# A change to a kernel

A Trainium2 kernel in raw Bass. Each change is traced through the code before it is run; then its result is given, and at the end why.

## The inputs

From the reference program:

~~~python
D_MODEL = 1024
BATCH = 1
SEQ = 1024
DEPTH = 1
DEC_BATCH = 8
DEC_SEQ = 1
PAST_LEN = 8192
PAGE_SIZE = 128
N_MEM = 256
CHUNK = 64
CONV_W = 4
EPS = 1e-6
GDN_HEADS = 8
GDN_DK = 128
GDN_DV = 128
GDN_QK = GDN_HEADS * GDN_DK
GDN_V = GDN_HEADS * GDN_DV
GDN_CONV_CH = 2 * GDN_QK + GDN_V
SSM_DINNER = 2 * D_MODEL
SSM_HEADDIM = 64
SSM_HEADS = SSM_DINNER // SSM_HEADDIM
SSM_GROUPS = 8
SSM_DSTATE = 128
SSM_BC = SSM_GROUPS * SSM_DSTATE
SSM_CONV_CH = SSM_DINNER + 2 * SSM_BC
X_HEADS = 4
X_HEADDIM = D_MODEL // X_HEADS
D_FF = 4 * D_MODEL
IN_SPLITS = (GDN_CONV_CH, GDN_V, GDN_HEADS, GDN_HEADS, SSM_DINNER, SSM_CONV_CH, SSM_HEADS, D_MODEL, D_MODEL)
IN_COLS = GDN_CONV_CH + GDN_V + 2 * GDN_HEADS + SSM_DINNER + SSM_CONV_CH + SSM_HEADS + 2 * D_MODEL
kernel_name = "hybrid_gdn_ssd_memxattn_step"
~~~

The reference program's inputs, by name, type and shape:

~~~text
x_prompt: float32 [1, 1024, 1024]
x_sample: float32 [8, 1, 1024]
mem_prompt: float32 [1, 256, 1024]
state_gdn_conv: float32 [1, 8, 3, 3072]
state_gdn: float32 [1, 8, 8, 128, 128]
state_ssm_conv: float32 [1, 8, 3, 4096]
state_ssm: float32 [1, 8, 32, 64, 128]
cache_mem_k: float32 [1, 8, 256, 4, 256]
cache_mem_v: float32 [1, 8, 256, 4, 256]
g_mix: float32 [1, 1024]
w_in: float32 [1, 1024, 12336]
gdn_conv_w: float32 [1, 4, 3072]
gdn_A_log: float32 [1, 8]
gdn_dt_bias: float32 [1, 8]
gdn_norm_w: float32 [1, 128]
w_gdn_up: float32 [1, 1024, 1024]
ssm_conv_w: float32 [1, 4, 4096]
ssm_conv_b: float32 [1, 4096]
ssm_dt_bias: float32 [1, 32]
ssm_A_log: float32 [1, 32]
ssm_D: float32 [1, 32]
ssm_norm_w: float32 [1, 2048]
w_ssm_up: float32 [1, 2048, 1024]
w_out: float32 [1, 1024, 1024]
g_mem: float32 [1, 1024]
w_mk: float32 [1, 1024, 1024]
w_mv: float32 [1, 1024, 1024]
g_x: float32 [1, 1024]
w_cq: float32 [1, 1024, 1024]
w_co: float32 [1, 1024, 1024]
g_ff: float32 [1, 1024]
w_ff_up: float32 [1, 1024, 4096]
w_ff_down: float32 [1, 4096, 1024]
g_final: float32 [1024]
~~~

## The kernel

This version passes the check below. Parts that the changes do not touch are left out, as marked.

~~~python
from contextlib import ExitStack
import concourse.bass as bass
from concourse import mybir
F32 = mybir.dt.float32
F32R = mybir.dt.float32r
ALU = mybir.AluOpType
ACT = mybir.ActivationFunctionType
AX_X = mybir.AxisListType.X
P = 128
def wait(eng, sem, value):
    if isinstance(value, int) and value <= 0:
        return
    eng.wait_ge(sem, value)
class Banks:
    def __init__(self, base, names):
        self.base, self.place, self.per = dict(base), {}, {b: 0 for b in base}
        nxt, ring = 0, sorted(base)
        for name in names:
            if isinstance(name, tuple):
                name, bank = name
            else:
                bank = ring[nxt % len(ring)]
                nxt += 1
            self.place[name] = (bank, self.per[bank])
            self.per[bank] += 1
    def bank(self, name):
        return self.place[name][0]
    def before(self, name, it=0):
        b, n = self.place[name]
        return self.base[b] + it * self.per[b] + n
    def after(self, name, it=0):
        b, n = self.place[name]
        return it * self.per[b] + (self.base[b] + n + 1)
    def next_base(self, iterations=1):
        return {b: self.base[b] + iterations * self.per[b] for b in self.base}
def rounded(ap):
    return ap.bitcast(F32R)
class Lane:
    def __init__(self, eng, sem):
        self.eng, self.sem, self.n = eng, sem, 0
# ... lines 41 to 49 left out
    def restart(self):
        self.settle()
        self.eng.sem_clear(self.sem)
        self.n = 0
def hybrid_step(nc, io):
    x_prompt, x_sample, mem_prompt = io["x_prompt"], io["x_sample"], io["mem_prompt"]
    T, D = x_prompt.shape[1:]
    NB = x_sample.shape[0]
    NT = T + NB
    KT = D // P
    NC = T // P
    NG = 3
    GW = NT // NG
# ... lines 63 to 68 left out
    SG_N = 8
# ... lines 70 to 85 left out
    with ExitStack() as ctx:
# ... lines 87 to 90 left out
        def sem(name):
            return ctx.enter_context(nc.semaphore(name))
# ... lines 93 to 102 left out
        ones = sb("ones", P)
        triu = sb("triu", P)
        eps = sb("eps", 1)
        VT_N = 5 * KT + SDI // P + 1
        vt = sb("vt", VT_N)
# ... lines 108 to 122 left out
        xnv = xn[:, :].rearrange("p (k t) -> p k t", k=KT)
# ... lines 124 to 126 left out
        arena = sb("arena", AR)
        cut = [0]
        def carve(cols):
            a = cut[0]
            cut[0] += cols
            assert cut[0] <= AR, cut[0]
            return arena[:, a:a + cols]
        psum = ctx.enter_context(nc.psum_tensor("psum", [P, 8, 512], F32))
        slab_loaded = [sem(f"slab_loaded{i}") for i in range(2)]
        proj_full = sem("proj_full")
        proj_taken = sem("proj_taken")
        bank_full = {b: sem(f"bank_full{b}") for b in range(3, 8)}
        bank_taken = {b: sem(f"bank_taken{b}") for b in range(3, 8)}
        phase_done = sem("phase_done")
# ... lines 141 to 144 left out
        sq_ready = sem("sq_ready")
        rn_ready = sem("rn_ready")
        raw72_done, rows_ready, rx_ready, tab_exp = (sem(n) for n in ("raw72_done", "rows_ready", "rx_ready", "tab_exp"))
        dve_to_act, act_to_dve = sem("dve_to_act"), sem("act_to_dve")
# ... lines 149 to 161 left out
        sum_taken = sem("sum_taken")
# ... lines 163 to 173 left out
        x_used = sem("x_used")
        mem_loaded, mem_stored, copies_done, gfin_loaded = (
# ... lines 176 to 189 stand in the diff
        stored = sem("stored")
        w_in = io["w_in"][0].rearrange("(k p) c -> p k c", p=P)
        v_mix, v_mem, v_x, v_ff, v_fin, v_ssm = 0, KT, 2 * KT, 3 * KT, 4 * KT, 5 * KT
        v_gdn = v_ssm + SDI // P
        cut[0] = 0
# ... lines 195 to 216 left out
        cut[0] = 0
# ... lines 218 to 244 left out
        cut[0] = KT * NT
        tgate = [carve(NT) for _ in range(2)]
        mgst = [carve(NT) for _ in range(2)]
        cut[0] = 0
# ... lines 249 to 269 left out
        cut[0] = 0
        x1 = carve(KT * NT)
        x1v = x1.rearrange("p (k t) -> p k t", k=KT)
# ... lines 273 to 279 left out
        spare = table
        M_N, XH_N = io["cache_mem_k"].shape[2], io["cache_mem_k"].shape[3]
        MT, XD = M_N // P, D // XH_N
        assert MT == 2 and XD == 2 * P and KT * P == XH_N * XD and NB == 2 * XH_N
        x_scale = float(XD) ** -0.5
        cut[0] = KT * NT
        qT = carve(KT * NT)
        at_from = cut[0]
        carve(KT * NT)
        at = overlay("at", "arena", at_from, KT * NT)
        xlow = overlay("xlow", "xn", 0, KT * NT)
        xlowv = xlow.rearrange("p (k t) -> p k t", k=KT)
        atv = at.rearrange("p (k t) -> p k t", k=KT)
        KTm = carve(KT * M_N)
# ... lines 294 to 305 stand in the diff
            at_[0] += n
            return buf[:, at_[0] - n:at_[0]]
        qtok = part(xn, cut2, D)
# ... lines 309 to 313 left out
        qrep = [spare(D), spare(D)]
        wparts = overlay("wparts", "tables", 0, 4 * KT * P)
        wh, wl = ([wparts[:, (2 * part_ + i) * KT * P:(2 * part_ + i + 1) * KT * P] for i in range(2)]
# ... lines 317 to 322 stand in the diff
        mx4, sm4, r4 = ([spare(1) for _ in range(2)] for _ in range(3))
        e4 = [spare(M_N) for _ in range(2)]
        cut[0] = KT * NT
        hA = carve(KT * NT)
        assert cut[0] == 2 * KT * NT
# ... lines 328 to 336 stand in the diff
                           + ["vt"] + [f"ct{i}" for i in range(4)]
# ... lines 338 to 363 left out
        ssm_plan = Banks(gdn_plan.next_base(GH_N), snames)
        SFILL = {"rw": 8, "tb": 8, "tx": 16, "cb": 24, "scan": 8, "fs": 8, "decode": 0, "norm": 16}
        SSTEPS = ["rw", "tb", "tx", "cb"] + [f"scan{c}" for c in range(NC)] + ["fs", "decode", "norm"]
        def sfills(step):
# ... lines 368 to 376 stand in the diff
        attn_plan = Banks(mem_plan.next_base(), anames)
        ff_plan = Banks(attn_plan.next_base(XH_N), ["fst", "fb0", "fb1", "fb2", "zst"]
# ... lines 379 to 381 left out
        W_UPB = W_SSM + 6 * SG_N
        W_OUT = W_UPB + 3 * KT
# ... lines 384 to 386 left out
        V_UPB = 3 * KT
        V_OUT = V_UPB + 3 * KT
        W_MK = W_OUT + KT
        W_MV = W_MK + KT
        W_CQ = W_MV + KT
        W_CO = W_CQ + KT
        W_FU = W_CO + KT
        FQ_N = FF // P // KT
        W_SPLIT = W_CQ
        A_MV = A_UPB + 3 * KT
        A_CQ = A_MV + KT
        A_END = A_CQ + 3 * KT
# ... lines 399 to 407 stand in the diff
        def cols(ap, c):
# ... lines 409 to 411 left out
        def spread(col, n=P):
            return col.unsqueeze(2).broadcast_to([col.shape[0], col.shape[1], n])
        def per_chunk(mat, n):
            return mat.unsqueeze(1).broadcast_to([mat.shape[0], n, mat.shape[1]])
        SETUP_ENDS = 5
        @block.sync
        def _(sp):
# ... lines 419 to 576 left out
            def square_slabs(base, w):
                wv = w.rearrange("(k p) c -> p k c", p=P)
                with sp.Fori(0, wv.shape[2] // P // 2) as pair:
                    j = pair * 2
                    for i in range(2):
                        load_slab(base, j, i, wv[:, :, bass.ds(j * P + i * P, P)])
# ... lines 583 to 589 stand in the diff
            sp.dma_start(io["p_mem_k"][0, 0].rearrange("(t p) h d -> p t (h d)", p=P), Ktok).then_inc(mem_stored, 16)
            def split_slab(base, it, k, src):
                n = base - W_SPLIT + k
                if isinstance(it, int) and it + n < 2:
                    sp.wait_ge(proj_full, 3 * (it + base + k - 1))
                else:
                    sp.wait_ge(w_split, it + (n - 1))
# ... lines 597 to 641 left out
        def _(pe):
            def hand(plan, name, it, mms):
                b = plan.bank(name)
                wait(pe, bank_taken[b], plan.before(name, it))
                for mm in mms(psum[:, b, :]):
                    last = mm
                last.then_inc(bank_full[b], 1)
            def taken(plan, name, it=0):
                pe.wait_ge(bank_taken[plan.bank(name)], plan.after(name, it))
            def stats(sq, n, bank, col=0, k=KT):
                for c in range(NC + 1):
                    a, z = token_range(c)
                    for i in range(k):
                        yield pe.matmul(bank[:, col + c:col + c + 1], sq[i][:, a:z], ones[:, 0:1],
                                        start=(i == 0), stop=(i == k - 1))
            def across(bank, rn, cs, at=0):
                for c in cs:
                    if c < NC:
                        yield pe.matmul(bank[:, (c % 4) * P:(c % 4 + 1) * P], rn(c).broadcast_to([P, P]), ident[:, :],
                                        start=True, stop=True)
                    else:
                        yield pe.matmul(bank[:, at:at + NB], rn(c).broadcast_to([P, P]), ident[:, P - NB:P],
                                        start=True, stop=True)
# ... lines 665 to 954 left out
            with pe.Fori(1, KT // 2) as pair:
                j = pair * 2
# ... lines 957 to 983 stand in the diff
                    for i in range(2):
                        pe.wait_ge(slab_loaded[(base + i) % 2], 8 * j + 16 * ((base + i) // 2 + 1))
                        pe.wait_ge(sem_, j + (count + i - 1))
                        for t in range(MT):
                            for k in range(KT):
                                mm = pe.matmul(psum[:, i, t * P:(t + 1) * P], mn[:, k, t * P:(t + 1) * P],
# ... lines 990 to 1016 stand in the diff
                            pe.matmul(out, w_hi, x_hi, start=(k == 0), stop=False)
# ... lines 1018 to 1032 stand in the diff
                                 ident[:, :]) for i in range(4)))
            G = attn_plan
            with pe.Fori(0, XH_N) as h:
# ... lines 1036 to 1045 left out
                for s in range(2):
# ... lines 1047 to 1066 left out
                    hand(G, f"os{s}", h, lambda bk, s=s: (
                        pe.matmul(bk[:, k:k + 1], vc[s][:, t, k * P:(k + 1) * P],
                                  pT8[s][:, t * XH_N + k // 2:t * XH_N + k // 2 + 1], start=(t == 0), stop=(t == MT - 1))
                        for k in range(KT) for t in range(MT)))
# ... lines 1071 to 1091 stand in the diff
                    hand(G, f"y{c}_{j}", 0, lambda bk, j=j, a=a, z=z: (
                        pe.transpose(cols(bk, i), x1v[:, 4 * j + i, a:z], ident[:, :]) for i in range(4)))
        @block.scalar
        def _(act):
            lane = Lane(act, act_step)
            def got(plan, name, it=0):
                b = plan.bank(name)
                act.wait_ge(bank_full[b], plan.after(name, it))
                return psum[:, b, :]
            def move(plan, name, it, dst, src, func=ACT.Copy, **kw):
                act.activation(dst, src(got(plan, name, it)), func, **kw).then_inc(bank_taken[plan.bank(name)], 1)
# ... lines 1103 to 1340 left out
            for s_ in (ssd_stored, stf_stored, yb_stored):
                act.wait_ge(s_, 32 * SG_N)
            act.wait_ge(srw_stored, 96 * SG_N)
            act.drain().then_inc(phase_done, 1)
            act.wait_ge(phase_done, 20)
            for i in range(2):
                merge_gate((0,), W_UPB + 3 * i, 0, 0, tgate2[i], (mg_ready, 0))
            with act.Fori(1, KT // 2) as pair:
# ... lines 1349 to 1382 stand in the diff
            with act.Fori(0, KT // 2) as pair:
                j = pair * 2
                for i in range(2):
                    for n in range(3):
                        act.wait_ge(proj_full, 3 * j + (3 * (W_CQ + i) + n + 1))
                        act.activation(qT[:, bass.ds(j * NT + (i * NT + n * GW), GW)], psum[:, n, 0:GW], ACT.Copy
                                       ).then_inc(proj_taken, 1)
# ... lines 1390 to 1392 left out
            with act.Fori(0, XH_N) as h:
                for s in range(2):
                    act.wait_ge(mx_ready, 2 * h + s + 1)
                    for i in range(2):
# ... lines 1397 to 1403 stand in the diff
                        move(G, f"qb{s}{i}", h, qrep[s][:, i * 512:(i + 1) * 512], lambda bk: bk)
                for s in range(2):
# ... lines 1406 to 1408 left out
                    move(G, f"st{s}", h, e4[s][0:XH_N, :], lambda bk: bk[0:XH_N, 0:M_N], ACT.Exp,
                         scale=x_scale, bias=mx4[s][0:XH_N, :], accum_out=sm4[s][0:XH_N, :])
                    for k in range(2):
                        act.activation(rounded(atB[:, bass.ds(h * 2 * NT + (k * NT + s * 512), 512)]),
                                       got(G, f"o{s}{k}", h), ACT.Copy).then_inc(ohi_ready, 1)
# ... lines 1414 to 1434 stand in the diff
            lane = Lane(dve, dve_step)
            def got(plan, name, it=0):
                b = plan.bank(name)
                dve.wait_ge(bank_full[b], plan.after(name, it))
                return psum[:, b, :]
            def give(plan, name, ins):
                ins.then_inc(bank_taken[plan.bank(name)], 1)
            def taken(plan, name, it=0):
                dve.wait_ge(bank_taken[plan.bank(name)], plan.after(name, it))
            def do(ins):
                lane.step(ins)
                lane.settle()
            def conv_step(y, x, col, i, bias, done):
# ... lines 1448 to 1454 left out
                ins = dve.scalar_tensor_tensor(out=y[:, T:NT], in0=col[:, i:24:3], scalar=col[:, 24 + i:25 + i],
# ... lines 1456 to 1647 left out
                give(G, "ks", dve.tensor_tensor(v8n, v8n, hs8[:, NB:2 * NB], ALU.mult))
# ... lines 1649 to 1726 left out
            def body(g, more):
# ... lines 1728 to 1835 left out
                for j, name in enumerate(("nb0", "nb1", "nb8")):
                    bk = got(G, name, g)
                    a, z = j * 512, min((j + 1) * 512, NT)
                    for q in range(2):
                        ins = dve.scalar_tensor_tensor(out=yT[q][:, a:z], in0=yT[q][:, a:z],
# ... lines 1841 to 1857 left out
            def mixed(j, i):
                m = mg[:, bass.ds(j * NT + i * NT, NT)]
                for n in range(3):
# ... lines 1861 to 1866 left out
                    dst = mg[:, bass.ds(j * NT + (i * NT + n * GW), GW)]
                    dve.tensor_tensor(dst, dst, tsum[:, c], ALU.add).then_inc(sum_taken, 1)
            mixed(0, 0)
            mixed(0, 1)
            with dve.Fori(1, KT // 2) as pair:
                j = pair * 2
                lane.restart()
# ... lines 1874 to 1930 stand in the diff
            lane.restart()
            with dve.Fori(0, XH_N) as h:
# ... lines 1933 to 1938 left out
                dve.tensor_copy(vh, Vtok[:, :, bass.ds(h * XD, XD)]).then_inc(vh_ready, 1)
                for s in range(2):
                    for i in range(2):
# ... lines 1942 to 1948 stand in the diff
                def key_products(s, t):
# ... lines 1950 to 1989 left out
                probs4(1)
# ... lines 1991 to 2022 stand in the diff
            for c in range(NC + 1):
# ... lines 2024 to 2031 left out
        def _(pool):
            lane = Lane(pool, pool_step)
            def do(ins):
                lane.step(ins)
                lane.settle()
# ... lines 2037 to 2103 left out
            def body(g):
# ... lines 2105 to 2107 left out
                for q in range(2):
                    sv = ssd[:, q * NB * P:(q + 1) * NB * P].rearrange("p (b n) -> p b n", b=NB)
                    ins = pool.tensor_tensor(sv, sv, spread(shx[:, 17 * q + NB:17 * q + 2 * NB]), ALU.mult)
                ins.then_inc(ssd_ready, 1)
            body(0)
            with pool.Fori(1, SG_N) as g:
# ... lines 2114 to 2132 stand in the diff
                pool.wait_ge(proj_full, 3 * it + 3 * (base + i - 1))
                waited()
                do(pool.tensor_scalar(rounded(wh[slot]), slab[slot][:, :], 1.0, None, ALU.mult))
                pool.tensor_tensor(rounded(wl[slot]), slab[slot][:, :], wh[slot], ALU.subtract).then_inc(w_split, 1)
            def split_all(base, first=0):
# ... lines 2138 to 2140 left out
                with pool.Fori(1, KT // 2) as pair:
                    j = pair * 2
# ... lines 2143 to 2149 stand in the diff
            with pool.Fori(0, XH_N) as h:
                for s in range(2):
# ... lines 2152 to 2157 left out
                    pool.wait_ge(bank_taken[G.bank(f"qb{s}1")], G.after(f"qb{s}1", h))
                    pool.tensor_tensor(kc[s][:, 1, :], kc[s][:, 1, :], qrep[s], ALU.mult).then_inc(kprod_ready, 1)
                lane.restart()
            pool.wait_ge(s8_ready, 2 * XH_N)
            pool.wait_ge(bank_full[G.bank("os1")], G.after("os1", XH_N - 1))
# ... lines 2163 to 2169 stand in the diff
INPUTS = ("x_prompt", "x_sample", "mem_prompt", "state_gdn_conv", "state_gdn", "state_ssm_conv", "state_ssm",
          "cache_mem_k", "cache_mem_v", "g_mix", "w_in", "gdn_conv_w", "gdn_A_log", "gdn_dt_bias", "gdn_norm_w",
# ... lines 2172 to 2184 left out
def kernel(**inputs):
# ... lines 2186 to 2190 left out
    for name in INPUTS:
        arrays[f"in_{name}_dram"] = a = np.ascontiguousarray(inputs[name])
        io[name] = nc.dram_tensor(f"in_{name}_dram", a.shape, mybir.dt.from_np(a.dtype), kind="ExternalInput").ap()
    outs = output_shapes(inputs)
    for i, (name, shape) in enumerate(outs.items()):
        io[name] = nc.dram_tensor(f"out_{i}_dram", shape, F32, kind="ExternalOutput").ap()
# ... lines 2197 to 2199 left out
~~~

## The check

Each version is built for the chip and then run in the instruction-level simulator with its race detector on. The run must end, and the outputs must be finite and agree with the reference within bounds. A version can fail by a data race, a semaphore race, a deadlock, NaN or inf, wrong values, a read of memory that it has not written, or a refusal by the build. The simulator fills memory that was never written with NaN and refuses most reads of bytes that still belong to an earlier tile. The race detector takes semaphore waits and drains, with what follows from them, as order. Queue order serves between TensorE's matmuls and transposes, except in the row-tile case below; on another engine it does not order a compute instruction's write after an earlier compute instruction's read, whatever the distance. It also counts as data races, when nothing orders them, two engines on one PSUM bank and 32-partition quadrant, reads included; two matmuls from different row tiles of one tiling mode into one bank and quadrant; and two Pool instructions in which different Q7 cores both read or both write the same 16 partitions, the cores being counted from each operand's start partition. A wait on an engine's compute instruction covers its earlier compute instructions. Most reads of SBUF or PSUM bytes last written under another tensor's name are refused, padding included.

## Change 1, to the kernel above

~~~diff
--- before.py
+++ after.py
@@ -176,14 +176,14 @@
             sem(n) for n in ("mem_loaded", "mem_stored", "copies_done", "gfin_loaded"))
         kc_loaded = [sem(f"kc_loaded{i}") for i in range(2)]
         vc_loaded = [sem(f"vc_loaded{i}") for i in range(2)]
+        xsq_ready, xacc_done, xh_ready, xl_ready = (sem(n) for n in ("xsq_ready", "xacc_done", "xh_ready", "xl_ready"))
+        xrn_ready, mrn_ready, mn_ready, q8s_ready, rnb_ready, hsq_ready = (
+            sem(n) for n in ("xrn_ready", "mrn_ready", "mn_ready", "q8s_ready", "rnb_ready", "hsq_ready"))
         q_ready, vh_ready, mx_ready, rs_ready, p_ready = (
             sem(n) for n in ("q_ready", "vh_ready", "mx_ready", "rs_ready", "p_ready"))
         kprod_ready, s8_ready, m4_ready, p4_ready = (
             sem(n) for n in ("kprod_ready", "s8_ready", "m4_ready", "p4_ready"))
         w_split = sem("w_split")
-        xt_ready = sem("xt_ready")
-        xr_ready = sem("xr_ready")
-        xs_ready = sem("xs_ready")
         hr_ready, h_ready = sem("hr_ready"), sem("h_ready")
         ohi_ready = sem("ohi_ready")
         yt_ready, y_stored = sem("yt_ready"), sem("y_stored")
@@ -294,12 +294,12 @@
         Vtok = carve(MT * D).rearrange("p (t c) -> p t c", t=MT)
         kc = [carve(MT * D).rearrange("p (t c) -> p t c", t=MT) for _ in range(2)]
         vc = [carve(MT * D).rearrange("p (t c) -> p t c", t=MT) for _ in range(2)]
-        memtok, memT, memsq = kc[0], kc[1].rearrange("p t c -> p (t c)"), vc[0].rearrange("p t c -> p (t c)")
+        memtok, memT, memsq = kc[0], kc[1].rearrange("p t c -> p (t c)"), vc[0]
+        cacc, csq = KTm[:, 0:NT], Vtok.rearrange("p t c -> p (t c)")[:, 0:NT]
         r1 = overlay("r1", "arena", KT * NT, KT * NT)
         xB, atB = at, r1
         xBv, atBv = (t.rearrange("p (k t) -> p k t", k=KT) for t in (xB, atB))
-        memTv, memsqv = (m.rearrange("p (k m) -> p k m", k=KT) for m in (memT, memsq))
-        mn = qT[:, 0:KT * M_N].rearrange("p (k m) -> p k m", k=KT)
+        mn = memT.rearrange("p (k m) -> p k m", k=KT)
         Ktok = qT[:, KT * M_N:KT * M_N + MT * D].rearrange("p (t c) -> p t c", t=MT)
         cut2 = [0]
         def part(buf, at_, n):
@@ -317,6 +317,7 @@
                   for part_ in range(2))
         tcut[0] = 4 * KT * P
         xstat, xrn, mstat, mrn = spare(9), spare(9), spare(MT), spare(MT)
+        xsc, nxs = spare(9), spare(9)
         nmx, psm, prs = ([spare(4) for _ in range(2)] for _ in range(3))
         s8 = [spare(MT * XH_N).rearrange("p (t h) -> p t h", t=MT) for _ in range(2)]
         pT8 = [spare(MT * XH_N) for _ in range(2)]
@@ -328,9 +329,14 @@
         cut[0] += KT * NT
         hB = overlay("hB", "arena", cut[0], KT * NT)
         carve(KT * NT)
+        fend = cut[0]
         gfin = carve(D)
+        carve(8)
+        facc = arena[:, fend:fend + NT]
+        rnB, fsq = carve(NT), carve(NT)
         hlow = r1
-        hlowv, hBv = (t.rearrange("p (k t) -> p k t", k=KT) for t in (hlow, hB))
+        xF, hidden = hB, at
+        hlowv, hiddenv, xFv = (t.rearrange("p (k t) -> p k t", k=KT) for t in (hlow, hidden, xF))
         ytok = arena[:, KT * NT:KT * NT + 9 * D].rearrange("p (c d) -> p c d", c=9)
         base0 = {b: 0 for b in range(3, 8)}
         setup_plan = Banks(base0, [f"xt{t}_{j}" for t in range(9) for j in range(2)]
@@ -368,9 +374,8 @@
             n = lambda s: SFILL[s.rstrip("0123456789")]
             i = SSTEPS.index(step)
             return sum(n(s) for s in SSTEPS[:i]), sum(n(s) for s in SSTEPS[:i + 1])
-        mem_plan = Banks(ssm_plan.next_base(SG_N), ["mt00", "mt01", "mt10", "mt11", "xst", "mst", "mbc",
-                                                    "xb0", "xb1", "xb2"] + [f"kt{i}" for i in range(4)]
-                         + ["qt0", "qt1"])
+        mem_plan = Banks(ssm_plan.next_base(SG_N), ["mt00", "mt01", "mt10", "mt11", "xst", "xr8"]
+                         + [f"kt{i}" for i in range(4)] + ["qt0", "qt1"])
         anames = [f"{n}{s}{i}" for s in range(2) for n in ("sc", "qb") for i in range(2)]
         for s in range(2):
             anames += [f"pt{s}0", f"pt{s}1", f"st{s}", f"o{s}0", f"o{s}1", f"pb{s}", f"os{s}"]
@@ -399,9 +404,10 @@
         V_MK = V_OUT + 3 * KT
         V_CO = V_MK + KT
         V_FU = V_CO + 3 * KT
-        V_Q = 6 * KT
+        V_Q = 3 * KT
+        A_Q = 3 * KT
         SQ_SSM, RN_SSM = KT + 3 * GH_N, 1 + 2 * GH_N
-        SQ_X, RN_X = SQ_SSM + 2 * SG_N, RN_SSM + SG_N
+        SQ_F = SQ_SSM + 2 * SG_N
         block = ctx.enter_context(nc.Block())
         def token_range(c):
             return (c * P, (c + 1) * P) if c < NC else (NT - P, NT)
@@ -583,7 +589,6 @@
             sp.wait_ge(sum_taken, V_OUT)
             sp.dma_start(memtok, mem_prompt[0].rearrange("(t p) c -> p t c", p=P)).then_inc(mem_loaded, 16)
             square_slabs(W_OUT, io["w_out"][0])
-            sp.drain().then_inc(phase_done, 1)
             square_slabs(W_MK, io["w_mk"][0])
             square_slabs(W_MV, io["w_mv"][0])
             sp.wait_ge(sum_taken, V_MK + KT)
@@ -957,27 +962,19 @@
                 up_b(j, 0, False)
                 up_b(j, 1, False)
             pe.wait_ge(sum_taken, V_OUT)
-            with pe.Fori(0, KT // 2) as pair:
-                j = pair * 2
+            def out_pair(j):
                 project(j, W_OUT, 0, 48, lambda u, n: (sum_taken, 3 * j + (V_OUT + 3 * u + n - 2)), [mgv, mgv])
-            pe.drain().then_inc(phase_done, 1)
-            pe.wait_ge(phase_done, 25)
             G = mem_plan
+            out_pair(0)
             pe.wait_ge(mem_loaded, 16)
             for t in range(MT):
                 for j in range(2):
                     hand(G, f"mt{t}{j}", 0, lambda bk, t=t, j=j: (
                         pe.transpose(cols(bk, i), memtok[:, t, (4 * j + i) * P:(4 * j + i + 1) * P], ident[:, :])
                         for i in range(4)))
-            pe.wait_ge(sq_ready, SQ_X + KT)
-            hand(G, "xst", 0, lambda bk: stats([xnv[:, k, :] for k in range(KT)], NT, bk))
-            pe.wait_ge(sq_ready, SQ_X + KT + 1)
-            hand(G, "mst", 0, lambda bk: (
-                pe.matmul(bk[:, c:c + 1], memsqv[:, k, c * P:(c + 1) * P], ones[:, 0:1], start=(k == 0),
-                          stop=(k == KT - 1)) for c in range(MT) for k in range(KT)))
-            pe.wait_ge(rn_ready, RN_X + 1)
-            hand(G, "mbc", 0, lambda bk: across(bk, lambda c: mrn[:, c:c + 1], range(MT)))
-            taken(G, "mbc")
+            with pe.Fori(1, KT // 2) as pair:
+                out_pair(pair * 2)
+            pe.wait_ge(mn_ready, 1)
             def mem_rows(base, sem_, count):
                 with pe.Fori(0, KT // 2) as pair:
                     j = pair * 2
@@ -990,27 +987,28 @@
                                                slabv[(base + i) % 2][:, k, :], start=(k == 0), stop=(k == KT - 1))
                         mm.then_inc(proj_full, 3)
             mem_rows(W_MK, sum_taken, V_MK)
-            pe.wait_ge(rn_ready, RN_X + 2)
-            for j in range(3):
-                hand(G, f"xb{j}", 0, lambda bk, j=j: across(
-                    bk, lambda c: xrn[:, c:c + 1], range(4 * j, min(4 * j + 4, NC + 1))))
+            pe.wait_ge(xacc_done, KT - 1)
+            hand(G, "xst", 0, lambda bk: stats([cacc], NT, bk, 0, 1))
             pe.wait_ge(sum_taken, V_MK + KT)
             mem_rows(W_MV, proj_taken, A_MV)
+            pe.wait_ge(xrn_ready, 1)
+            hand(G, "xr8", 0, lambda bk: across(bk, lambda c: xrn[:, c:c + 1], [NC]))
             for q in range(4):
                 hand(G, f"kt{q}", 0, lambda bk, q=q: (
                     pe.transpose(cols(bk, 2 * i + t), Ktok[:, t, (2 * q + i) * P:(2 * q + i + 1) * P], ident[:, :])
                     for i in range(2) for t in range(MT)))
-            def project3(it, base, before, hi, lo, at_group=None, late=None):
+            def project3(it, base, before, hi, lo, ready=None, late=None):
                 for u in range(2):
                     slot = (base + u) % 2
                     pe.wait_ge(w_split, it + (base - W_SPLIT + u + 1))
                     for n in range(3):
                         wait(pe, *before(u, n))
-                        if at_group is not None and u == 0:
-                            pe.wait_ge(*at_group(n))
                         for k in range(KT):
-                            if late is not None and u == 0 and n == 0 and k == KT - 1:
-                                pe.wait_ge(*late)
+                            if u == 0 and n == 0:
+                                if ready is not None:
+                                    pe.wait_ge(*ready(k))
+                                if late is not None and k == KT - 1:
+                                    pe.wait_ge(*late)
                             w_hi, w_lo = (rounded(w[slot][:, k * P:(k + 1) * P]) for w in (wh, wl))
                             x_hi, x_lo = (rounded(x[:, k, n * GW:(n + 1) * GW]) for x in (hi, lo))
                             out = psum[:, n, 0:GW]
@@ -1018,15 +1016,19 @@
                             pe.matmul(out, w_hi, x_lo, start=False, stop=False)
                             mm = pe.matmul(out, w_lo, x_hi, start=False, stop=(k == KT - 1))
                         mm.then_inc(proj_full, 1)
-            def project_all(base, before, hi, lo, at_group=None, late=None):
-                project3(0, base, lambda u, n: before(0, u, n), hi, lo, at_group, late)
-                with pe.Fori(1, KT // 2) as pair:
+            def project_all(base, before, hi, lo, ready=None, late=None, beside=()):
+                for i in range(max(1, len(beside))):
+                    project3(2 * i, base, lambda u, n: before(2 * i, u, n), hi, lo, ready if i == 0 else None,
+                             late if i == 0 else None)
+                    if beside:
+                        beside[i]()
+                with pe.Fori(max(1, len(beside)), KT // 2) as pair:
                     j = pair * 2
                     project3(j, base, lambda u, n: before(j, u, n), hi, lo)
             pe.wait_ge(proj_taken, A_CQ)
             project_all(W_CQ, lambda j, u, n: (proj_taken, 3 * j + (A_CQ + 3 * u + n - 2)), xBv, xlowv,
-                        at_group=lambda n: (xs_ready, 2 * n + 2))
-            pe.wait_ge(proj_taken, A_END)
+                        ready=lambda k: (xl_ready, k + 1))
+            pe.wait_ge(q8s_ready, 1)
             for j in range(2):
                 hand(G, f"qt{j}", 0, lambda bk, j=j: (
                     pe.transpose(bk[0:NB, i * P:(i + 1) * P], qT[:, (4 * j + i) * NT + T:(4 * j + i + 1) * NT],
@@ -1071,21 +1073,25 @@
             taken(G, "os1", XH_N - 1)
             project_all(W_CO, lambda j, u, n: (sum_taken, 3 * j + (V_CO + 3 * u + n - 2)), atBv, atv)
             G = ff_plan
-            pe.wait_ge(sq_ready, SQ_X + 2 * KT + 1)
-            hand(G, "fst", 0, lambda bk: stats([xnv[:, k, :] for k in range(KT)], NT, bk))
-            pe.wait_ge(rn_ready, RN_X + 3)
-            for j in range(3):
-                hand(G, f"fb{j}", 0, lambda bk, j=j: across(
-                    bk, lambda c: xrn[:, c:c + 1], range(4 * j, min(4 * j + 4, NC + 1))))
+            def ff_sums():
+                pe.wait_ge(xacc_done, 2 * (KT - 1))
+                hand(G, "fst", 0, lambda bk: stats([facc], NT, bk, 0, 1))
+            def ff_spread():
+                pe.wait_ge(xrn_ready, 2)
+                for j in range(3):
+                    hand(G, f"fb{j}", 0, lambda bk, j=j: across(
+                        bk, lambda c: xrn[:, c:c + 1], range(4 * j, min(4 * j + 4, NC + 1))))
             for q in range(FQ_N):
-                base, v0 = W_FU + 2 * KT * q, V_FU + V_Q * q
-                project_all(base, lambda j, u, n: (sum_taken, 3 * j + (v0 + 3 * u + n - 2)), xBv, xlowv,
-                            at_group=(lambda n: (xs_ready, 6 + 2 * n + 2)) if q == 0 else None)
+                base, v0, a0 = W_FU + 2 * KT * q, V_FU + V_Q * q, A_END + A_Q * q
+                project_all(base, lambda j, u, n: (sum_taken, v0 - 2 + n) if isinstance(j, int) and j + u == 0 else
+                            (proj_taken, 3 * j + (a0 + 3 * u + n - 2)), xFv, xlowv,
+                            ready=(lambda k: (xl_ready, KT + k + 1)) if q == 0 else None,
+                            beside=(ff_sums, ff_spread) if q == 0 else ())
                 pe.wait_ge(h_ready, KT * q + KT - 1)
-                project_all(base + KT, lambda j, u, n: (sum_taken, 3 * j + (v0 + 3 * KT + 3 * u + n - 2)), hBv, hlowv,
-                            late=(h_ready, KT * q + KT))
-            pe.wait_ge(sq_ready, SQ_X + 3 * KT + 1)
-            hand(G, "zst", 0, lambda bk: stats([xnv[:, k, :] for k in range(KT)], NT, bk))
+                project_all(base + KT, lambda j, u, n: (proj_taken, a0 + A_Q - 2 + n) if isinstance(j, int) and j + u == 0 else
+                            (sum_taken, 3 * j + (v0 + 3 * u + n - 2)), hiddenv, hlowv, late=(h_ready, KT * q + KT))
+            pe.wait_ge(xacc_done, 3 * (KT - 1))
+            hand(G, "zst", 0, lambda bk: stats([xnv[:, 0, :]], NT, bk, 0, 1))
             for c in range(NC + 1):
                 a, z = token_range(c)
                 for j in range(2):
@@ -1349,34 +1355,38 @@
                 j = pair * 2
                 for i in range(2):
                     merge_gate((9 * j,), W_UPB + 3 * i, 0, j, tgate2[i], (sum_taken, 3 * j + (V_UPB + 3 * (i - 1))))
+            G = mem_plan
+            def residual_tile(k, v0, accs, acc, sq, hi, gain):
+                act.wait_ge(sum_taken, v0 + 3 * (k + 1))
+                wait(act, xacc_done, accs + k - 1)
+                act.activation(acc if k == 0 else sq, x1v[:, k, :], ACT.Square).then_inc(xsq_ready, 1)
+                if hi is not None:
+                    act.activation(rounded(hi[:, k, :]), x1v[:, k, :], ACT.Copy, scale=vt[:, gain + k:gain + k + 1]
+                                   ).then_inc(xh_ready, 1)
             for k in range(KT):
-                act.wait_ge(sum_taken, V_OUT + 3 * (k + 1))
-                act.activation(xnv[:, k, :], x1v[:, k, :], ACT.Square).then_inc(sq_ready, 1)
-            act.drain().then_inc(phase_done, 1)
-            act.wait_ge(phase_done, 25)
-            G = mem_plan
-            for t in range(MT):
-                for j in range(2):
-                    move(G, f"mt{t}{j}", 0, memTv[:, 4 * j:4 * j + 4, t * P:(t + 1) * P],
-                         lambda bk: bk.rearrange("p (k i) -> p k i", k=4))
-            for name in ("mt00", "mt01", "mt10", "mt11"):
-                act.wait_ge(bank_taken[G.bank(name)], G.after(name))
-            act.activation(memsq, memT, ACT.Square).then_inc(sq_ready, 1)
+                residual_tile(k, V_OUT, 0, cacc, csq, xBv, v_x)
+                if k == 1:
+                    act.wait_ge(mem_loaded, 16)
+                    for t in range(MT):
+                        ins = act.activation(memsq[:, t, :], memtok[:, t, :], ACT.Square, accum_out=mstat[:, t:t + 1])
+                    ins.then_inc(act_to_dve, 1)
+                    act.wait_ge(act_to_dve, 5)
+                    act.activation(mstat, mstat, ACT.Sqrt, scale=1.0 / D, bias=eps[:, :]).then_inc(act_to_dve, 1)
             move(G, "xst", 0, xstat, lambda bk: bk[:, 0:9], ACT.Sqrt, scale=1.0 / D, bias=eps[:, :])
-            move(G, "mst", 0, mstat, lambda bk: bk[:, 0:MT], ACT.Sqrt, scale=1.0 / D, bias=eps[:, :])
-            act.wait_ge(bank_taken[G.bank("mbc")], G.after("mbc"))
+            act.wait_ge(mrn_ready, 1)
+            with act.Fori(0, KT // 2) as pair:
+                j = pair * 2
+                for i in range(2):
+                    act.wait_ge(proj_full, 3 * j + 3 * (W_MV + i + 1))
+                    for t in range(MT):
+                        ins = act.activation(Vtok[:, t, bass.ds(j * P + i * P, P)], psum[:, i, t * P:(t + 1) * P],
+                                             ACT.Copy, scale=mrn[:, t:t + 1])
+                    ins.then_inc(proj_taken, 1)
             for b in range(2):
                 act.dma_start(kc[b], io["cache_mem_k"][0, b].rearrange("(t p) h d -> p t (h d)", p=P)
                               ).then_inc(kc_loaded[b], 16)
                 act.dma_start(vc[b], io["cache_mem_v"][0, b].rearrange("(t p) h d -> p t (h d)", p=P)
                               ).then_inc(vc_loaded[b], 16)
-            with act.Fori(0, KT // 2) as pair:
-                j = pair * 2
-                for i in range(2):
-                    act.wait_ge(proj_full, 3 * j + 3 * (W_MV + i + 1))
-                    act.activation(Vtok[:, :, bass.ds(j * P + i * P, P)],
-                                   psum[:, i, 0:MT * P].rearrange("p (t c) -> p t c", t=MT), ACT.Copy
-                                   ).then_inc(proj_taken, 1)
             for q in range(4):
                 move(G, f"kt{q}", 0, KTm[:, q * 512:(q + 1) * 512], lambda bk: bk)
             act.wait_ge(mem_stored, 16)
@@ -1397,7 +1407,7 @@
                         bk = got(G, f"sc{s}{i}", h)
                         for c in range(2):
                             ins = act.activation(pr[s][:, 2 * i + c, :], bk[:, c * M_N:(c + 1) * M_N], ACT.Exp,
-                                                 scale=x_scale, bias=nmx[s][:, 2 * i + c:2 * i + c + 1],
+                                                 scale=xsc[:, 4 * s + 2 * i + c:4 * s + 2 * i + c + 1], bias=nmx[s][:, 2 * i + c:2 * i + c + 1],
                                                  accum_out=psm[s][:, 2 * i + c:2 * i + c + 1])
                         ins.then_inc(bank_taken[G.bank(f"sc{s}{i}")], 1)
                     for i in range(2):
@@ -1414,21 +1424,34 @@
                     move(G, f"pb{s}", h, pT8[s], lambda bk: bk[:, 0:MT * XH_N])
             G = ff_plan
             for k in range(KT):
-                act.wait_ge(sum_taken, V_CO + 3 * (k + 1))
-                act.activation(xnv[:, k, :], x1v[:, k, :], ACT.Square).then_inc(sq_ready, 1)
-            move(G, "fst", 0, xstat, lambda bk: bk[:, 0:9], ACT.Sqrt, scale=1.0 / D, bias=eps[:, :])
-            for q in range(FQ_N):
+                residual_tile(k, V_CO, KT - 1, facc, fsq, xFv, v_ff)
+            def relu(j, q):
+                for n in range(3):
+                    act.wait_ge(proj_full, 3 * j + (3 * (W_FU + 2 * KT * q) + n + 1))
+                    act.activation(hA[:, bass.ds(j * NT + n * GW, GW)], psum[:, n, 0:GW], ACT.Relu
+                                   ).then_inc(proj_taken, 1)
+            def high(j, q):
+                act.wait_ge(hsq_ready, j + (KT * q + 1))
+                act.activation(rounded(hidden[:, bass.ds(j * NT, NT)]), hA[:, bass.ds(j * NT, NT)], ACT.Copy
+                               ).then_inc(hr_ready, 1)
+            for j in range(4):
+                relu(j, 0)
+                if j == 1:
+                    move(G, "fst", 0, xstat, lambda bk: bk[:, 0:9], ACT.Sqrt, scale=1.0 / D, bias=eps[:, :])
+            for j in range(3):
+                move(G, f"fb{j}", 0, rnB[:, j * 512:min((j + 1) * 512, NT)],
+                     lambda bk, j=j: bk[:, 0:min(512, NT - j * 512)])
+            for j in range(4, KT):
+                relu(j, 0)
+                high(j - 4, 0)
+            for j in range(4, KT):
+                high(j, 0)
+            for q in range(1, FQ_N):
                 with act.Fori(0, KT) as j:
-                    for n in range(3):
-                        act.wait_ge(proj_full, 3 * j + (3 * (W_FU + 2 * KT * q) + n + 1))
-                        act.activation(hA[:, bass.ds(j * NT + n * GW, GW)], psum[:, n, 0:GW], ACT.Relu
-                                       ).then_inc(proj_taken, 1)
-                    act.wait_ge(sum_taken, 3 * j + (V_FU + V_Q * q + 3))
-                    act.activation(rounded(hB[:, bass.ds(j * NT, NT)]), hA[:, bass.ds(j * NT, NT)], ACT.Copy
-                                   ).then_inc(hr_ready, 1)
+                    relu(j, q)
+                    high(j, q)
             for k in range(KT):
-                act.wait_ge(sum_taken, V_FU + V_Q * FQ_N - 3 * KT + 3 * (k + 1))
-                act.activation(xnv[:, k, :], x1v[:, k, :], ACT.Square).then_inc(sq_ready, 1)
+                residual_tile(k, V_FU + V_Q * (FQ_N - 1), 2 * (KT - 1), xnv[:, 0, :], xnv[:, 1 + k % 2, :], None, 0)
             move(G, "zst", 0, xstat, lambda bk: bk[:, 0:9], ACT.Sqrt, scale=1.0 / D, bias=eps[:, :])
         @block.vector
         def _(dve):
@@ -1874,57 +1897,61 @@
                 mixed(j, 0)
                 mixed(j, 1)
             dve.wait_ge(x1_loaded, 16)
-            with dve.Fori(0, KT // 2) as pair:
-                j = pair * 2
-                for i in range(2):
-                    for n in range(3):
-                        dve.wait_ge(proj_full, 3 * j + (3 * (W_OUT + i) + n + 1))
-                        dst = x1[:, bass.ds(j * NT + (i * NT + n * GW), GW)]
-                        dve.scalar_tensor_tensor(out=dst, in0=psum[:, n, 0:GW], scalar=0.5, in1=dst,
-                                                 op0=ALU.mult, op1=ALU.add).then_inc(sum_taken, 1)
-            dve.drain().then_inc(phase_done, 1)
-            dve.wait_ge(phase_done, 25)
             lane.restart()
             G = mem_plan
-            taken(G, "mst")
-            dve.reciprocal(mrn, mstat).then_inc(rn_ready, 1)
-            dve.reciprocal(xrn, xstat).then_inc(rn_ready, 1)
-            bk = got(G, "mbc")
+            def residual_tile(k, done, acc, sq, hi, gain):
+                dve.wait_ge(xsq_ready, done // (KT - 1) * KT + k + 1)
+                if k:
+                    wait(dve, xacc_done, done + k - 1)
+                    dve.tensor_tensor(acc, acc, sq, ALU.add).then_inc(xacc_done, 1)
+                if hi is not None:
+                    dve.wait_ge(xh_ready, done // (KT - 1) * KT + k + 1)
+                    dve.scalar_tensor_tensor(out=rounded(xlowv[:, k, :]), in0=x1v[:, k, :],
+                                             scalar=vt[:, gain + k:gain + k + 1], in1=hi[:, k, :],
+                                             op0=ALU.mult, op1=ALU.subtract).then_inc(xl_ready, 1)
             for k in range(KT):
-                ins = dve.scalar_tensor_tensor(out=mn[:, k, :], in0=memTv[:, k, :], scalar=vt[:, v_mem + k:v_mem + k + 1],
-                                               in1=bk[:, 0:M_N], op0=ALU.mult, op1=ALU.mult)
-            give(G, "mbc", ins)
+                for n in range(3):
+                    dve.wait_ge(proj_full, 3 * (W_OUT + k) + n + 1)
+                    dst = x1[:, k * NT + n * GW:k * NT + (n + 1) * GW]
+                    dve.scalar_tensor_tensor(out=dst, in0=psum[:, n, 0:GW], scalar=0.5, in1=dst,
+                                             op0=ALU.mult, op1=ALU.add).then_inc(sum_taken, 1)
+                dve.wait_ge(sum_taken, V_OUT + 3 * (k + 1))
+                if k == 1:
+                    for t in range(MT):
+                        for j in range(2):
+                            bk = got(G, f"mt{t}{j}").rearrange("p (k i) -> p k i", k=4)
+                            ins = dve.tensor_tensor(mn[:, 4 * j:4 * j + 4, t * P:(t + 1) * P], bk,
+                                                    spread(vt[:, v_mem + 4 * j:v_mem + 4 * j + 4]), ALU.mult)
+                            give(G, f"mt{t}{j}", ins)
+                    for t in range(MT):
+                        for j in range(2):
+                            taken(G, f"mt{t}{j}")
+                    dve.sem_inc(mn_ready, 1)
+                if k:
+                    residual_tile(k - 1, 0, cacc, csq, xBv, v_x)
+            dve.wait_ge(act_to_dve, 6)
+            dve.reciprocal(mrn, mstat).then_inc(mrn_ready, 1)
+            residual_tile(KT - 1, 0, cacc, csq, xBv, v_x)
+            dve.wait_ge(mrn_ready, 1)
             with dve.Fori(0, KT // 2) as pair:
                 j = pair * 2
                 for i in range(2):
                     dve.wait_ge(proj_full, 3 * j + 3 * (W_MK + i + 1))
-                    dve.tensor_copy(Ktok[:, :, bass.ds(j * P + i * P, P)],
-                                    psum[:, i, 0:MT * P].rearrange("p (t c) -> p t c", t=MT)).then_inc(sum_taken, 1)
-            def normed(plan, name, v):
-                for j in range(3):
-                    bk = got(plan, f"{name}{j}")
-                    a, z = j * 512, min((j + 1) * 512, NT)
-                    for k in range(KT):
-                        ins = dve.scalar_tensor_tensor(out=xnv[:, k, a:z], in0=x1v[:, k, a:z],
-                                                       scalar=vt[:, v + k:v + k + 1], in1=bk[:, 0:z - a],
-                                                       op0=ALU.mult, op1=ALU.mult)
-                        if k == KT // 2 - 1:
-                            ins.then_inc(xt_ready, 1)
-                        if k == KT - 1:
-                            give(plan, f"{name}{j}", ins)
-                        if j and k in (0, KT // 2):
-                            low_part(j - 1, k // (KT // 2))
-                for i in range(2):
-                    low_part(2, i)
-            def low_part(j, i):
-                norms[0] += 1
-                dve.wait_ge(xr_ready, norms[0])
-                a, z = j * 512, min((j + 1) * 512, NT)
-                ks = slice(i * KT // 2, (i + 1) * KT // 2)
-                dve.tensor_tensor(rounded(xlowv[:, ks, a:z]), xnv[:, ks, a:z], xBv[:, ks, a:z], ALU.subtract
-                                  ).then_inc(xs_ready, 1)
-            norms = [0]
-            normed(G, "xb", v_x)
+                    for t in range(MT):
+                        ins = dve.tensor_scalar(Ktok[:, t, bass.ds(j * P + i * P, P)], psum[:, i, t * P:(t + 1) * P],
+                                                mrn[:, t:t + 1], None, ALU.mult)
+                    ins.then_inc(sum_taken, 1)
+            taken(G, "xst")
+            dve.reciprocal(xrn, xstat).then_inc(xrn_ready, 1)
+            dve.wait_ge(xrn_ready, 1)
+            dve.tensor_scalar(xsc, xrn, x_scale, None, ALU.mult)
+            do(dve.tensor_scalar(nxs, xrn, -x_scale, None, ALU.mult))
+            bk = got(G, "xr8")
+            dve.wait_ge(proj_taken, A_END)
+            q8 = qT.rearrange("p (k t) -> p k t", k=KT)[:, :, T:NT]
+            give(G, "xr8", dve.tensor_tensor(q8, q8, per_chunk(bk[:, 0:NB], KT), ALU.mult))
+            taken(G, "xr8")
+            dve.sem_inc(q8s_ready, 1)
             for name in ("qt0", "qt1"):
                 taken(G, name)
             G = attn_plan
@@ -1942,7 +1969,7 @@
                         bk = got(G, f"sc{s}{i}", h)
                         do(dve.tensor_reduce(nmx[s][:, 2 * i:2 * i + 2], bk.rearrange("p (c m) -> p c m", c=2),
                                              AX_X, ALU.max))
-                    dve.tensor_scalar(nmx[s], nmx[s], -x_scale, None, ALU.mult).then_inc(mx_ready, 1)
+                    dve.tensor_tensor(nmx[s], nmx[s], nxs[:, 4 * s:4 * s + 4], ALU.mult).then_inc(mx_ready, 1)
                 for s in range(2):
                     taken(G, f"sc{s}1", h)
                     dve.reciprocal(prs[s], psm[s]).then_inc(rs_ready, 1)
@@ -1991,32 +2018,56 @@
                 low_output(1)
                 out4(1)
                 lane.restart()
-            with dve.Fori(0, KT // 2) as pair:
-                j = pair * 2
-                for i in range(2):
-                    for n in range(3):
-                        dve.wait_ge(proj_full, 3 * j + (3 * (W_CO + i) + n + 1))
-                        dst = x1[:, bass.ds(j * NT + (i * NT + n * GW), GW)]
-                        dve.tensor_tensor(dst, dst, psum[:, n, 0:GW], ALU.add).then_inc(sum_taken, 1)
             G = ff_plan
+            def added(k, wbase):
+                for n in range(3):
+                    dve.wait_ge(proj_full, 3 * (wbase + k) + n + 1)
+                    dst = x1[:, k * NT + n * GW:k * NT + (n + 1) * GW]
+                    dve.tensor_tensor(dst, dst, psum[:, n, 0:GW], ALU.add).then_inc(sum_taken, 1)
+            for k in range(KT):
+                added(k, W_CO)
+                dve.wait_ge(sum_taken, V_CO + 3 * (k + 1))
+                if k:
+                    residual_tile(k - 1, KT - 1, facc, fsq, xFv, v_ff)
+            residual_tile(KT - 1, KT - 1, facc, fsq, xFv, v_ff)
             taken(G, "fst")
-            dve.reciprocal(xrn, xstat).then_inc(rn_ready, 1)
-            normed(G, "fb", v_ff)
+            dve.reciprocal(xrn, xstat).then_inc(xrn_ready, 1)
+            for j in range(3):
+                taken(G, f"fb{j}")
+            def square(j, q):
+                dve.wait_ge(proj_taken, 3 * j + (A_END + A_Q * q + 3))
+                tile = hA[:, bass.ds(j * NT, NT)]
+                do(dve.tensor_tensor(tile, tile, rnB, ALU.mult))
+                dve.tensor_tensor(tile, tile, tile, ALU.mult).then_inc(hsq_ready, 1)
+            def low(j, q):
+                dve.wait_ge(hr_ready, j + (KT * q + 1))
+                tile = bass.ds(j * NT, NT)
+                dve.tensor_tensor(rounded(hlow[:, tile]), hA[:, tile], hidden[:, tile], ALU.subtract
+                                  ).then_inc(h_ready, 1)
             for q in range(FQ_N):
-                with dve.Fori(0, KT) as j:
-                    for n in range(3):
-                        dve.wait_ge(proj_taken, 3 * j + (A_END + 3 * KT * q + n + 1))
-                        hidden = hA[:, bass.ds(j * NT + n * GW, GW)]
-                        dve.tensor_tensor(hidden, hidden, psum[:, n, 0:GW], ALU.mult).then_inc(sum_taken, 1)
-                    dve.wait_ge(hr_ready, j + (KT * q + 1))
-                    tile = bass.ds(j * NT, NT)
-                    dve.tensor_tensor(rounded(hlow[:, tile]), hA[:, tile], hB[:, tile], ALU.subtract
-                                      ).then_inc(h_ready, 1)
-                with dve.Fori(0, KT) as j:
-                    for n in range(3):
-                        dve.wait_ge(proj_full, 3 * j + (3 * (W_FU + 2 * KT * q + KT) + n + 1))
-                        dst = x1[:, bass.ds(j * NT + n * GW, GW)]
-                        dve.tensor_tensor(dst, dst, psum[:, n, 0:GW], ALU.add).then_inc(sum_taken, 1)
+                if q == 0:
+                    for j in range(KT):
+                        square(j, q)
+                        if j:
+                            low(j - 1, q)
+                    low(KT - 1, q)
+                else:
+                    with dve.Fori(0, KT) as j:
+                        lane.restart()
+                        square(j, q)
+                        low(j, q)
+                if q < FQ_N - 1:
+                    with dve.Fori(0, KT) as j:
+                        for n in range(3):
+                            dve.wait_ge(proj_full, 3 * j + (3 * (W_FU + 2 * KT * q + KT) + n + 1))
+                            dst = x1[:, bass.ds(j * NT + n * GW, GW)]
+                            dve.tensor_tensor(dst, dst, psum[:, n, 0:GW], ALU.add).then_inc(sum_taken, 1)
+                else:
+                    for k in range(KT):
+                        added(k, W_FU + 2 * KT * q + KT)
+                        if k:
+                            residual_tile(k - 1, 2 * (KT - 1), xnv[:, 0, :], xnv[:, 1 + (k - 1) % 2, :], None, 0)
+                    residual_tile(KT - 1, 2 * (KT - 1), xnv[:, 0, :], xnv[:, 1 + (KT - 1) % 2, :], None, 0)
             taken(G, "zst")
             do(dve.reciprocal(xrn, xstat))
             dve.wait_ge(gfin_loaded, 16)
@@ -2114,19 +2165,6 @@
                 body(g)
             pool.drain().then_inc(phase_done, 1)
             pool.wait_ge(phase_done, 20)
-            pool.drain().then_inc(phase_done, 1)
-            pool.wait_ge(phase_done, 25)
-            def high_part(plan, name):
-                for j in range(3):
-                    a, z = j * 512, min((j + 1) * 512, NT)
-                    for i in range(2):
-                        if i == 0:
-                            pool.wait_ge(xt_ready, (0 if name == "xb" else 3) + j + 1)
-                        else:
-                            pool.wait_ge(bank_taken[plan.bank(f"{name}{j}")], plan.after(f"{name}{j}"))
-                        ks = slice(i * KT // 2, (i + 1) * KT // 2)
-                        pool.tensor_scalar(rounded(xBv[:, ks, a:z]), xnv[:, ks, a:z], 1.0, None, ALU.mult
-                                           ).then_inc(xr_ready, 1)
             def split(base, it, i):
                 slot = i % 2
                 pool.wait_ge(slab_loaded[slot], 8 * it + (16 * ((base + i) // 2) + 16))
@@ -2143,7 +2181,6 @@
                     for i in range(2):
                         split(base, j, i)
                     lane.restart()
-            high_part(mem_plan, "xb")
             split_all(W_CQ)
             G = attn_plan
             lane.restart()
@@ -2163,7 +2200,6 @@
             split_all(W_CO)
             for i in range(2):
                 split(W_FU, 0, i)
-            high_part(ff_plan, "fb")
             for q in range(FQ_N):
                 split_all(W_FU + 2 * KT * q, first=1 if q == 0 else 0)
                 split_all(W_FU + 2 * KT * q + KT)
~~~

### Trace

1. Hunks in order.
- Semaphores: xt/xr/xs_ready go; xsq, xacc, xh, xl, xrn, mrn, mn, q8s, rnb, hsq are added.
- Buffers: memsq stays vc[0], cacc is KTm[0:NT], csq is Vtok[0:NT], mn is memT (kc[1]); xsc, nxs get 9 columns each.
- FF buffers: facc at fend (gfin's bytes), rnB, fsq; xF = hB, hidden = at.
- mem_plan: 12 names; V_Q = 3*KT; A_Q = 3*KT.
- SP, PE, ACT, DVE, Pool: the 25-barrier goes.
- PE: mt transposes after out pair 0, xst after W_MK, xr8, per-k waits, ff_sums and ff_spread beside pairs.
- ACT: residual_tile, mrn scale on V, xsc in Exp, relu/high.
- DVE: residual_tile, mn, K scale, q8 scale, square/low, unrolled residual adds.
- Pool: high_part goes.

2. Removed barrier: which waits replace it? NT = 1032 and KT*NT = 8256. x1 is [0,8256), qT [8256,16512), at [16512,24768), KTm from 24768, Vtok from 26816, kc[0] 28864, kc[1] 30912, vc[0] 32960, the end 37056. ACT now writes at, cacc and csq, and DVE writes kc[1], while PE still reads mgv for later pairs. The definition of mg is left out. The old mn lay in qT and the new one does not, which suits an mg at [8256,16512), the one 8256-column range these writes leave free. The printed lines contradict nothing here.

3. Residual accumulation, first pass. ACT k=0 writes cacc; k=1 writes csq with wait value 0; k=2 waits `xacc_done` 1. DVE k=1 waits xsq_ready 2 and adds, giving xacc 1; k=7 gives 7. PE waits 7, then reads cacc. Second pass: ACT k=0 waits 6, k=2 waits 8; DVE waits xsq 8+k+1. Third: accs 14, xsq 16+k+1, slots 1+k%2 on both sides. The waits order every reuse.

4. Memory rows. mn is written from banks 3 to 6; DVE waits each mt release, then `dve.sem_inc(mn_ready, 1)`; PE waits it before W_MK. mstat: two accumulating activations, wait act_to_dve 5, Sqrt gives 6, DVE waits 6. The four earlier increments are unseen. mrn is per token, and tokens are K's and V's partitions, so the scale commutes with the product. The kc and vc DMAs now follow all V moves, whose proj_full waits cover PE's reads of kc[1]. Ktok writes follow proj_full of W_MK, thus all mgv reads.

5. mem_plan banks: mt 3,4,5,6; xst 7; xr8 3; kt 4,5,6,7; qt 3,4. PE hands them in that order. Could the new order stall? xst needs ACT k=7 and DVE k=7, neither of which needs xst. ACT's V moves need mrn_ready, given before W_MK; xr8 needs xrn_ready, given after xst. No cycle.

6. Scores. Chunk 4s+2i+c picks rn; bias is -x_scale*rn*max, scale x_scale*rn, and rn is positive. xsc has no increment of its own, but it precedes the `do` on nxs and mx_ready on DVE, and a wait covers earlier instructions. Decode columns are multiplied by xr8 after proj_taken A_END, and PE waits q8s_ready. `tensor_tensor` has one PSUM input, which is legal. The values hold.

7. FF counts. Tile idx reuses bank n after proj_taken A_END+3(idx-1)+n+1, which is 3*idx+A_END+n-2 as written. Tile 0 of q uses sum_taken v0-2+n. The down projection starts on a0+24-2+n. Each q adds 24 to both counters, as V_Q and A_Q say.

8. q=0 interlock. ACT: relu0, relu1, fst, relu2, relu3, fb0..2, relu4, high0, and so on. PE: pair 0, fst, pair 2, fb, then tile 4 on. DVE: square0, square1, low0, square2, low1. high0 needs hsq 1; low0 needs hr 1; high1 needs hsq 2, given before low0. All q=0 trips advance.

9. FF bytes. hA and hlow share [8256,16512); low(j) writes after high(j) read, through hr_ready. xF (hB) lies at 24768 to 33024 and is not rewritten afterwards. facc lies on gfin, whose DMA is in left-out SP lines, so its timing stays open. The arena end for fsq is 33024+3*1032 = 36120, below 37056.

10. DVE's lane under Fori. The attention loop ends with `lane.restart()`, so n = 0. For q=0 the Python loop calls `square` 8 times; each has one `do`, so n = 8 and the lane semaphore is 8. The fst reciprocal uses xrn_ready, not the lane.

11. For q=1 the code is `with dve.Fori(0, KT) as j: lane.restart(); square(j, q); low(j, q)`. The body is emitted once. `restart` calls `self.settle()`, then `sem_clear`, then n = 0. The body of settle is among the left-out lines. `do` uses it as the wait on the just stepped instruction, which means waiting for the current n. Emitted here, it is a wait for 8. Trip 0: the semaphore is 8, the wait passes, it is cleared, and square's one step makes it 1. Trip 1: the same wait for 8 meets a semaphore at 1, and only DVE's own later instructions increment it.

12. Could another loop show the form to be harmless? Attention restarts before its loop and at the body's end, so n is 0 at entry. The mixed loop restarts at the top after two peeled `mixed` calls like the body's own two, so counts can match. For q=2 and 3, n is 1 on entry and each trip leaves 1, which matches. Only q=1 enters with 8 against 1. Only a settle that skips an already awaited count would escape.

13. Consequence: DVE stops in q=1, trip 1, before square(1). ACT's high(1,1) waits hsq_ready 10, which does not come; PE waits for h_ready; SP and Pool stall behind them.

14. Weighing: the lane wait repeats on every schedule, provided settle waits for n. The gfin timing and mg's place are unseen and rank lower. The arithmetic and the other handshakes close. The forecast is a hang on the Vector queue in the second feed-forward quarter.

Verdict before the run: it deadlocks (chance of passing: 30 in 100).

### Result

The version deadlocked.

~~~text
DeadlockException: Deadlock detected!
simulate(): machine quiescent with 40 timeline(s) still parked — deadlock:
  core 0 I-13547: parked on SemWait { wait: SyncWait { sync_type: semaphore, id: 116, ant_name: Some("dve_step"), wait_mode: sem_ge_imm, wait_value: Some(8), wait_reg: None }, receive_overhead_ns: 11 }
  core 0 I-14365: parked on SemWait { wait: SyncWait { sync_type: semaphore, id: 102, ant_name: Some("proj_full"), wait_mode: sem_ge_reg, wait_value: None, wait_reg: Some("Pool_tmp_14362") }, receive_overhead_ns: 8 }
  core 0 I-14835: parked on SemWait { wait: SyncWait { sync_type: semaphore, id: 200, ant_name: Some("hsq_ready"), wait_mode: sem_ge_reg, wait_value: None, wait_reg: Some("Activation_tmp_10621") }, receive_overhead_ns: 4 }
  core 0 I-7184: parked on SemWait { wait: SyncWait { sync_type: semaphore, id: 103, ant_name: Some("proj_taken"), wait_mode: sem_ge_reg, wait_value: None, wait_reg: Some("PE_tmp_7181") }, receive_overhead_ns: 29 }
~~~

## Trying a fix

Step 11 of the trace found this fault. The message's I-13547, parked on `dve_step` with wait_value 8, is the wait emitted inside the q=1 loop. The `lane.restart()` that carries that count must stand before the loop, with another at the body's end.

~~~diff
--- before.py
+++ after.py
@@ -2053,8 +2053,9 @@
                     low(KT - 1, q)
                 else:
+                    lane.restart()
                     with dve.Fori(0, KT) as j:
-                        lane.restart()
                         square(j, q)
                         low(j, q)
+                        lane.restart()
                 if q < FQ_N - 1:
                     with dve.Fori(0, KT) as j:
~~~

The wait for 8 now runs once, before the loop. Every trip starts from a cleared semaphore, steps once, waits for 1 and clears again, the form that the attention loop already uses. The totals of the other semaphores are unchanged. The remaining risk is what the hang hid: the reuse of gfin's bytes by facc, whose DMA timing is unprinted, and the final normalisation. The recounted handshakes close, so a pass is likelier than not. Chance of passing: 80 in 100.

The patched version passed the check.

The pass confirms that the DVE lane counts now agree on entry to the feed-forward loops for q=1 to 3 and on every trip. The patched version was not run on a chip. The patch cures the fault. It keeps the order of `square` and `low` and gives up no part of the change. The printed lines show no other place to mend.

## Why change 1 failed

A wait value fixed at emission must suit every trip of an emitted loop. The rule comes from the code, where the body is emitted once; `settle` itself is left out. Before the change the feed-forward loops on DVE made no lane steps and held no wait on the lane. A chip would hang too (not run): the debugging page of the Trainium skill lists unsatisfiable semaphore waits as a cause of kernel hangs.

The trace in hindsight. The forecast before the run was right, by the right cause. Steps 10 and 11 decided it.

Step 13 is false in "PE waits for h_ready". ACT finishes `relu(0)` and `relu(1)` of q=1, so `proj_taken` reaches a0+6. PE's tile 3, n=0 needs a0+9-2 = a0+7, so it parks on `proj_taken`, as the message prints.

Step 11 rested on the left-out `settle`; the message settles that. Step 2's place for `mg` was a guess, and step 12's remark on the mixed loop rested on left-out lines. The patched version keeps the `mg` and gfin lines, and its pass settles those doubts for the simulator only.

To carry over. When a loop is partly unrolled ahead of an emitted loop, compare each constant wait at the top of the body with the semaphore at first entry and after one trip. The loop can go on only if the semaphore reaches the constant in both cases. Where it goes above the constant, the compute steps that the wait does not count must be covered by another wait or an explicit drain before the clear.
